# A change to a kernel

A Trainium2 kernel in raw Bass. Each change is traced through the code before it is run; then its result is given, and at the end why.

## The inputs

From the reference program:

~~~python
D_MODEL = 1024
BATCH = 1
SEQ = 256
DEPTH = 2
HEAD_DIM = 64
CONV_CH = 512
CONV_WIDTH = 31
WB_HEADS = 8
WB_KV_HEADS = 2
WINDOW = 128
BLOCK = 128
NA_HEADS = 8
GRID_W = 64
NA_KH_MAX = 8
NA_KW = 16
REL_BUCKETS = 32
REL_MAX_DIST = 128
D_FF = 2816
N_EXPERTS = 8
TOP_K = 2
D_FF_EXPERT = 3584
N_DENSE = (DEPTH + 1) // 2
N_MOE = DEPTH // 2
EPS = 1e-6
NEG_INF = -1e30
A_IN = 2 * CONV_CH
B_Q = WB_HEADS * HEAD_DIM
B_KV = WB_KV_HEADS * HEAD_DIM
C_W = NA_HEADS * HEAD_DIM
GATE_COLS = 3 * D_MODEL
IN_COLS = A_IN + B_Q + 2 * B_KV + 3 * C_W + GATE_COLS
SPLITS = (A_IN, A_IN + B_Q, A_IN + B_Q + B_KV, A_IN + B_Q + 2 * B_KV, A_IN + B_Q + 2 * B_KV + 3 * C_W)
kernel_name = "hybrid_conv_window_neighbourhood_moe_encoder"
_drawn_inputs = setup_inputs
def setup_inputs(seed: int = 0) -> dict:
    key = jax.random.key(seed)
    ks = iter(jax.random.split(key, 40))
    def nrm(shape, scale):
        return jax.random.normal(next(ks), shape, jnp.float32) * scale
    def gain(shape):
        return 1.0 + nrm(shape, 0.02)
    D = D_MODEL
    return {
        "x": nrm((BATCH, SEQ, D), 1.0),
        "t5_rel_bias": nrm((REL_BUCKETS, WB_HEADS), 0.1),
        "attn_norm_g": gain((DEPTH, D)),
        "w_in": nrm((DEPTH, D, IN_COLS), D ** -0.5),
        "gate_b": nrm((DEPTH, GATE_COLS), 0.02),
        "conv_dw_w": nrm((DEPTH, CONV_WIDTH, CONV_CH), CONV_WIDTH ** -0.5),
        "conv_dw_b": nrm((DEPTH, CONV_CH), 0.02),
        "conv_ln_g": gain((DEPTH, CONV_CH)),
        "conv_ln_b": nrm((DEPTH, CONV_CH), 0.02),
        "conv_w_out": nrm((DEPTH, CONV_CH, D), CONV_CH ** -0.5),
        "wb_qn_g": gain((DEPTH, HEAD_DIM)),
        "wb_kn_g": gain((DEPTH, HEAD_DIM)),
        "wb_sink": nrm((DEPTH, WB_HEADS), 0.5),
        "wb_w_out": nrm((DEPTH, B_Q, D), B_Q ** -0.5),
        "na_qn_g": gain((DEPTH, HEAD_DIM)),
        "na_kn_g": gain((DEPTH, HEAD_DIM)),
        "na_rpb": nrm((DEPTH, 2 * NA_KH_MAX - 1, 2 * NA_KW - 1, NA_HEADS), 0.1),
        "na_w_out": nrm((DEPTH, C_W, D), C_W ** -0.5),
        "w_o": nrm((DEPTH, D, D), D ** -0.5),
        "ffn_norm_g": gain((DEPTH, D)),
        "ffn_w1": nrm((N_DENSE, D, D_FF), D ** -0.5),
        "ffn_w3": nrm((N_DENSE, D, D_FF), D ** -0.5),
        "ffn_w2": nrm((N_DENSE, D_FF, D), D_FF ** -0.5),
        "moe_w_router": nrm((N_MOE, D, N_EXPERTS), D ** -0.5),
        "moe_b_router": nrm((N_MOE, N_EXPERTS), 0.01),
        "moe_w1": nrm((N_MOE, N_EXPERTS, D, D_FF_EXPERT), D ** -0.5),
        "moe_w3": nrm((N_MOE, N_EXPERTS, D, D_FF_EXPERT), D ** -0.5),
        "moe_w2": nrm((N_MOE, N_EXPERTS, D_FF_EXPERT, D), D_FF_EXPERT ** -0.5),
    }
def setup_inputs(seed=0):
    import zlib
    import numpy as np
    out = dict(_drawn_inputs(seed))
    spreads = {}
    factors = {'gate_b': 3.722,
     'wb_qn_g': 5.755,
     'wb_kn_g': 5.197,
     'wb_sink': 8.0,
     'na_qn_g': 4.851,
     'na_kn_g': 3.565,
     'moe_b_router': 3.459}
    for name, (base, spread) in spreads.items():
        noise = np.random.default_rng([zlib.crc32(name.encode()), seed]).standard_normal(out[name].shape)
        drawn = base * np.exp(spread * noise) if base else spread * noise
        out[name] = __import__('jax').numpy.asarray(drawn.astype(out[name].dtype))
    for name, factor in factors.items():
        out[name] = (out[name] * factor).astype(out[name].dtype)
    return out
~~~

## The kernel

This version passes the check below. Parts that the changes do not touch are left out, as marked.

~~~python
from contextlib import ExitStack
import concourse.bass as bass
import numpy as np
from concourse import mybir
F32 = mybir.dt.float32
F32R = mybir.dt.float32r
I32 = mybir.dt.int32
U32 = mybir.dt.uint32
ALU = mybir.AluOpType
ACT = mybir.ActivationFunctionType
AX = mybir.AxisListType
P = 128
D = 1024
S = 256
KT = D // P
DEPTH = 2
CONV_CH = 512
TAPS = 31
PAD = TAPS // 2
HD = 64
HEADS = 8
# ... lines 22 to 26 left out
E = 8
# ... lines 28 to 30 left out
RPB_W = 2 * GRID_W - 1
# ... lines 32 to 39 left out
CON = {"ident": 0, "ones": 128, "blk": 256, "eps": 384, "eps64": 385, "namask": 386, "tri": 450, "iota": 578, "iota8": 834}
NCON = 842
NKEEP = 450
CHUNK = 2048
PIECE = 1024
NRAW = 6
NSPL = 4
LEAD = NSPL
TAPS_PER_PIECE = 4
FFJ = [4] * (D_FF // 512) + ([D_FF % 512 // P] if D_FF % 512 else [])
EJ = D_FFE // 512
# ... lines 51 to 58 stand in the diff
    w += [gate("B", 0), gate("B", 1), out("B", 0), out("B", 1), gate("C", 0), gate("C", 1), out("C", 0), out("C", 1),
          gate("A", 0), gate("A", 1), out("A", 0), out("A", 1)]
# ... lines 61 to 70 left out
SHAPE = {key: (nk, ncol) for key, _, _, nk, _, ncol in BLOCKS}
FIRST = {}
NPIECES = 0
for _key, _, _, _nk, _, _nc in BLOCKS:
    FIRST[_key] = NPIECES
# ... lines 76 to 78 left out
    nk, ncol = SHAPE[key]
# ... lines 80 to 93 left out
ACT_EVAC = [b[0] for b in BLOCKS if b[0][1][:1] in "gbcf" and b[0][1][:2] not in ("f3", "f2")]
DVE_EVAC = [b[0] for b in BLOCKS if b[0] not in ACT_EVAC and b[0][1][:2] not in ("f2", "wo")]
def block_steps(key, mid=()):
    return [("half0", key), ("half1", key), ("evac", key)] if not mid else \
        [("half0", key)] + list(mid) + [("half1", key), ("evac", key)]
# ... lines 99 to 123 stand in the diff
                use.append(((l, f"o{key[1]}"), "dve"))
# ... lines 125 to 132 stand in the diff
    def fire(self, ins, key):
        self.n += 1
        assert self.order[key] == self.n, (key, self.order[key], self.n)
        ins.then_inc(self.sem, 1)
    def wait(self, eng, key):
        eng.wait_ge(self.sem, self.order[key])
def build_trunk(nc, A):
    with ExitStack() as ctx:
        def sb(name, cols, dt=F32, parts=P):
            return ctx.enter_context(nc.sbuf_tensor(name, [parts, cols], dt))
        def sem(name):
            return ctx.enter_context(nc.semaphore(name))
        def signal(name, order):
            return Signal(sem(name), order)
# ... lines 147 to 149 left out
        xT = sb("xT", KT * S)
# ... lines 151 to 153 left out
        merged = sb("merged", KT * S)
        conv = sb("conv", PIECE)
        gates = sb("gates", 2 * PIECE)
        big = sb("big", KT * S)
        vpad = sb("vpad", 4 * (S + 2 * PAD))
        qk = sb("qk", 14 * S)
        vB = sb("vB", 2 * P)
# ... lines 161 to 171 stand in the diff
        eps = con[:, CON["eps"]:CON["eps"] + 1]
        eps64 = con[:, CON["eps64"]:CON["eps64"] + 1]
# ... lines 174 to 184 left out
        def tile(t, m, w=S):
            return t[:, m * S:m * S + w]
# ... lines 187 to 189 left out
        Q = {"bq": 0, "bk": 4, "swap": 5, "cq": 6, "ck": 10}
# ... lines 191 to 193 left out
        par_loaded, con_loaded, tab_loaded = sem("par_loaded"), sem("con_loaded"), sem("tab_loaded")
        x_loaded = [sem(f"x_loaded{i}") for i in range(2)]
        ext_written, ext_psum, erev_ready, moe_con = sem("ext_written"), sem("ext_psum"), sem("erev_ready"), sem("moe_con")
        bias_loaded = [sem(f"bias_loaded{i}") for i in range(HEADS)]
        pad_zeroed = sem("pad_zeroed")
        L = range(DEPTH)
        act_evac, dve_evac = signal("act_evac", ACT_EVAC), signal("dve_evac", DVE_EVAC)
        aux_done = signal("aux_done", [k for k, _ in AUX if k[1][0] != "o"])
        x_ready = signal("x_ready", [(l, n, i) for l, n in ((0, "rms2"), (1, "rms1"), (1, "rms2")) for i in range(4)])
        aux_act = signal("aux_act", [k for k, w in AUX if w == "act"])
        aux_dve = signal("aux_dve", [k for k, w in AUX if w == "dve"])
        norms = [(l, n) for l in L for n in ("rms1", "rms2")]
        squared = signal("squared", [k + (i,) for k in norms for i in range(4)])
        h_ready = signal("h_ready", [k + (i,) for k in norms for i in range(4)])
# ... lines 208 to 220 stand in the diff
        g_hi, g_lo = signal("g_hi", range(len(FFJ))), signal("g_lo", range(len(FFJ)))
        dve_step = sem("dve_step")
# ... lines 223 to 243 left out
        def evacuated(eng, key):
            if key[1].startswith("wo"):
                x_ready.wait(eng, (key[0], "rms2", 2 * int(key[1][2]) + 1))
            else:
                (act_evac if key in act_evac.order else dve_evac).wait(eng, key)
# ... lines 249 to 253 left out
        def _(sp):
            def load_chunk(c, dst_view, src, when=None):
                if when is not None:
                    sp.wait_ge(lo_ready, when)
                sp.dma_start(dst_view, src).then_inc(raw_loaded[c % NRAW], 16)
            def slot_view(c, nk):
                s = c % NRAW
# ... lines 261 to 266 stand in the diff
                rows = CHUNK // ncol
                for k in range(k0, k0 + nk, rows):
# ... lines 269 to 271 left out
            def expert_loads(b):
                first = NPIECES // 2 + b * E * EP // 2
                with sp.Fori(0, E) as e:
                    cc = 0
                    for w, j in EBLOCKS:
                        for half in range(2):
                            n = first + cc
                            sp.wait_ge(lo_ready, e * EP + 2 * (n - NRAW) + 2)
                            src = A["moe_" + w][0, bass.ds(e, 1)].rearrange("o (k p) c -> p (o k) c", p=P)
                            if w == "w2":
                                src = src[:, 4 * j + 2 * half:4 * j + 2 * half + 2, :]
                            else:
                                src = src[:, 4 * half:4 * half + 4, 512 * j:512 * j + 512]
                            sp.dma_start(slot_view(n, 2 if w == "w2" else 4), src).then_inc(raw_loaded[n % NRAW], 16)
# ... lines 286 to 296 left out
        def _(pool):
# ... lines 298 to 316 left out
            aux_dve.wait(pool, (DEPTH - 1, "s15"))
            pool.dma_start(con2, A["con"][:, NKEEP:NCON]).then_inc(moe_con, 16)
            pool.dma_start(wr.rearrange("p (k e) -> p k e", k=KT),
                           A["moe_w_router"][0].rearrange("(k p) e -> p k e", p=P)).then_inc(moe_con, 16)
        @block.scalar
        def _(sc):
            split = [0]
            def split_hi(p, slot, chunk, chunk_turn, used):
# ... lines 325 to 329 left out
                sc.activation(whi[:, slot * PIECE:(slot + 1) * PIECE], raw[:, r:r + PIECE], ACT.Copy).then_inc(hi_ready, 1)
            def split_through(p):
                while split[0] <= min(p, NPIECES - 1):
                    q = split[0]
                    split_hi(q, q % NSPL, q // 2, q // 2 // NRAW, q - NSPL + 1 if q >= NSPL else None)
                    split[0] += 1
            def banks(key):
# ... lines 337 to 346 stand in the diff
                    else:
                        x_ready.wait(sc, key + (i,))
# ... lines 349 to 360 stand in the diff
                    h_ready.wait(sc, key + (i,))
                    h_hi.fire(sc.activation(hhi[:, i * 512:(i + 1) * 512], merged[:, i * 512:(i + 1) * 512], ACT.Copy),
                              key + (i,))
            def evacuate(key):
# ... lines 365 to 381 left out
                if name == "g":
                    if l:
                        g_lo.wait(sc, len(FFJ) - 1)
                    sc.activation(gates[:, 0:512], b0[:], ACT.Sigmoid)
# ... lines 386 to 405 stand in the diff
                elif name == "cv":
                    sc.activation(vC[:, 0:512], b0[:], ACT.Copy)
                    act_evac.fire(sc.activation(vC[:, 512:1024], b1[:], ACT.Copy), key)
                elif name.startswith("g"):
                    br, half = "ABC".index(name[1]), int(name[2])
                    dve_evac.wait(sc, (l, {"B": "a", "C": f"B{half}", "A": f"C{half}"}[name[1]]))
                    for i in range(4):
                        ins = sc.activation(gates[:, half * 1024 + i * S:half * 1024 + (i + 1) * S],
                                            (b0, b1)[i // 2][:, (i % 2) * S:(i % 2 + 1) * S], ACT.Sigmoid,
                                            bias=pcol("gate_b", l * 24 + br * 8 + half * 4 + i))
# ... lines 416 to 424 left out
            def softmax_exp(key):
                l, g = key
                z = 24 * (g % 2)
                neg_max.wait(sc, key)
                for n in range(4):
                    v = big[:, (g % 2 * 4 + n) * S:(g % 2 * 4 + n + 1) * S]
                    ins = sc.activation(v, v, ACT.Exp, bias=stat[:, z + 4 + n:z + 5 + n], accum_out=stat[:, z + 8 + n:z + 9 + n])
# ... lines 432 to 437 stand in the diff
                    turned.wait(sc, (l, h))
                    if h >= 2:
                        pv_done.wait(sc, (l, h - 2))
                    pT_ready.fire(sc.activation(pT[:, (h % 2) * 512:(h % 2 + 1) * 512], bank[6 + h % 2][:], ACT.Copy), (l, h))
            def apply(key):
                l, g = key
                o = cact["B" if g < 4 else "C"] + (g % 4) * S
                pv_done.wait(sc, (l, 2 * g + 1))
                o_hi.fire(sc.activation(act[:, o:o + S], auxbank((l, f"o{g}"))[:, 0:S], ACT.Copy), (l, g))
# ... lines 447 to 477 stand in the diff
                            ins = sc.activation(v, v, ACT.Silu, scale=pcol("ln_g", l * 4 + i), bias=pcol("ln_b", l * 4 + i))
                        ln_silu.fire(ins, l)
                        ln_silu.wait(sc, l)
# ... lines 481 to 492 stand in the diff
                for i in range(2):
# ... lines 494 to 496 left out
            sc.activation(stat[:, 42:44], stat[:, 40:42], ACT.Exp).then_inc(e_top, 1)
# ... lines 498 to 504 left out
            def expert_split(b, e, q):
# ... lines 506 to 511 left out
                sc.activation(whi[:, s * PIECE:(s + 1) * PIECE], raw[:, r:r + PIECE], ACT.Copy).then_inc(hi_ready, 1)
# ... lines 513 to 562 left out
        def _(dv):
# ... lines 564 to 569 left out
            def own(ins):
                dv.wait_ge(dve_step, did(ins))
            def split_lo_at(slot, r):
                w = slice(slot * PIECE, (slot + 1) * PIECE)
                dv.tensor_tensor(wlo[:, w], raw[:, r:r + PIECE], whi[:, w].bitcast(F32), ALU.subtract).then_inc(lo_ready, 1)
            def split_through(p):
                while split[0] <= min(p, NPIECES - 1):
                    q = split[0]
                    dv.wait_ge(hi_ready, q + 1)
                    split_lo_at(q % NSPL, (q // 2 % NRAW) * CHUNK + (q % 2) * PIECE)
                    split[0] += 1
            def banks(key):
                return [bank[2 * PAIR[key]], bank[2 * PAIR[key] + 1]]
            def auxbank(key):
                return bank[4 + AUX_AT[key] % 2]
            def lo_of(dst, src, hi):
# ... lines 586 to 593 stand in the diff
                    w = slice(i * 512, (i + 1) * 512)
                    h_hi.wait(dv, key + (i,))
                    h_lo.fire(lo_of(hlo[:, w], merged[:, w], hhi[:, w]), key + (i,))
                split_here = key != (1, "rms2")
# ... lines 598 to 607 stand in the diff
            def conv_taps(l, n):
                for _ in range(n):
# ... lines 610 to 618 left out
                    else:
                        conv_step.wait(dv, (l, j - 1, mt))
# ... lines 621 to 623 left out
            def evacuate(key):
# ... lines 625 to 665 left out
                        x_ready.fire(dv.tensor_tensor(v, v, b[:], ALU.add), (l, "rms2", 2 * half + i))
                elif name.startswith("f3"):
                    j = int(name[3:])
                    act_evac.wait(dv, (0, f"f1_{j}"))
# ... lines 670 to 679 left out
                else:
# ... lines 681 to 695 stand in the diff
                if g >= 2:
                    turned.wait(dv, (l, 2 * g - 3))
                elif l:
                    turned.wait(dv, (l - 1, 15))
# ... lines 700 to 705 stand in the diff
                        own(dv.tensor_tensor(v, v, namask.unsqueeze(1).broadcast_to([P, 6, GRID_W]), ALU.add))
                    k = (l, f"s{h}")
                    aux_done.wait(dv, k)
# ... lines 709 to 715 left out
                aux_dve.wait(dv, (l, f"s{2 * g + 1}"))
                own(dv.tensor_reduce(stat[:, z:z + 4], big[:, zb * S:(zb + 4) * S].rearrange("p (n k) -> p n k", n=4), AX.X, ALU.max))
                if g < 4:
                    sink = pcol("sink", (l * HEADS + 2 * g) * 2, 4)
# ... lines 720 to 737 stand in the diff
                k = (l, f"o{g}")
                o_hi.wait(dv, key)
                aux_dve.fire(lo_of(act[:, o + 1024:o + 1024 + S], auxbank(k)[:, 0:S], act[:, o:o + S]), k)
# ... lines 741 to 748 stand in the diff
                            if name in CONV_BLOCKS:
                                conv_taps(l, TAPS_PER_PIECE)
# ... lines 751 to 766 stand in the diff
                        v = conv[:, :].rearrange("p (m t) -> p m t", m=4)
# ... lines 768 to 787 stand in the diff
            dv.tensor_tensor(erev, bank[6][0:HEADS, 0:511], emask, ALU.add).then_inc(erev_ready, 1)
            dv.wait_ge(par_loaded, 16)
            gain = stat[:, 80:84]
            for l in L:
# ... lines 792 to 798 stand in the diff
            own(dv.memset(posm, 0.0))
# ... lines 800 to 913 left out
            dv.tensor_copy(stat[:, 93:94], stat[:, 93:94]).then_inc(acc_final, 1)
        @block.tensor
        def _(pe):
            def auxbank(key):
                return bank[4 + AUX_AT[key] % 2]
            def aux_wait(key):
# ... lines 920 to 927 stand in the diff
                pe.matmul(out, ahi, blo, start=False, stop=False, skip_group_check=True)
# ... lines 929 to 932 left out
            def project(key, todo):
                l, name = key
                nk, ncol = SHAPE[key]
                tiles = ncol // P
# ... lines 937 to 943 left out
                else:
# ... lines 945 to 948 left out
                    out = lambda mt: b[mt // 2][:, (mt % 2) * S:(mt % 2 + 1) * S]
# ... lines 950 to 968 stand in the diff
                        h_lo.wait(pe, (l, "m", k // 4))
                    vhi, vlo = piece_view(p, ncol)
                    for kk in range(PIECE // ncol):
                        first, last = k == 0, k == nk - 1
                        if name.startswith("f2"):
                            first, last = first and name == "f2_0", last and key == (0, f"f2_{len(FFJ) - 1}")
# ... lines 975 to 983 left out
                        if name != "cv":
                            for mt in range(tiles if name != "bkv" else 1):
                                c = slice(mt * P, (mt + 1) * P)
# ... lines 987 to 1000 stand in the diff
                off = 64 * (h % 2)
# ... lines 1002 to 1009 left out
            def turn(l, h):
# ... lines 1011 to 1013 left out
                elif l:
                    x_ready.wait(pe, (1, "rms1", 3))
# ... lines 1016 to 1022 left out
            def apply(l, h):
                k = (l, f"o{h // 2}")
                if h % 2 == 0:
                    aux_wait(k)
# ... lines 1027 to 1036 left out
            def walk(todo):
                for kind, key in todo:
# ... lines 1039 to 1069 stand in the diff
                        probs.wait(pe, key)
                        for h in (2 * name, 2 * name + 1):
# ... lines 1072 to 1076 left out
            pe.matmul(bank[6][0:HEADS, 0:511], table, onehot, start=True, stop=True).then_inc(ext_psum, 1)
            pe.wait_ge(con_loaded, 16)
            walk(STEPS[0] + FFN_STEPS + STEPS[1])
            pe.wait_ge(moe_con, 32)
            h_ready.wait(pe, (1, "rms2", 3))
# ... lines 1082 to 1199 left out
    con = np.zeros((P, NCON), np.float32)
    con[:, CON["ident"]:CON["ident"] + P] = np.eye(P)
    con[:, CON["ones"]:CON["ones"] + P] = 1.0
    half = np.arange(P) // HD
# ... lines 1204 to 1226 left out
    con, onehot, emask = constants()
    tiles = lambda a, n: a.reshape(DEPTH, n, P).transpose(2, 0, 1).reshape(P, DEPTH * n)
    par = np.concatenate([
        tiles(v["attn_norm_g"], KT), tiles(v["ffn_norm_g"], KT), tiles(v["gate_b"], 24),
        v["conv_dw_w"].reshape(DEPTH, TAPS, 4, P).transpose(3, 0, 2, 1).reshape(P, -1),
        tiles(v["conv_dw_b"], 4), tiles(v["conv_ln_g"], 4), tiles(v["conv_ln_b"], 4),
        *[np.tile(v[n].T, (2, 1)) for n in ("wb_qn_g", "wb_kn_g", "na_qn_g", "na_kn_g")],
        np.tile(np.repeat(v["wb_sink"].reshape(1, -1), 2, axis=1), (P, 1)),
# ... lines 1235 to 1238 left out
    xT = v["x"].reshape(S, KT, P).transpose(2, 1, 0).reshape(P, KT * S)
# ... lines 1240 to 1252 left out
~~~

## The check

Each version is built for the chip and then run in the instruction-level simulator with its race detector on. The run must end, and the outputs must be finite and agree with the reference within bounds. A version can fail by a data race, a semaphore race, a deadlock, NaN or inf, wrong values, a read of memory that it has not written, or a refusal by the build. The simulator fills memory that was never written with NaN and refuses most reads of bytes that still belong to an earlier tile.

## Change 1, to the kernel above

~~~diff
--- before.py
+++ after.py
@@ -51,8 +51,8 @@
 EP = 3 * EJ * 4
 CREDIT = 8
 def mixer_blocks(l):
-    w = [("bq", "w_in", 0, 8, 1024, 512), ("bkv", "w_in", 0, 8, 1536, 256), ("g", "w_in", 0, 8, 512, 512),
-         ("a", "w_in", 0, 8, 0, 512), ("cq", "w_in", 0, 8, 1792, 512), ("ck", "w_in", 0, 8, 2304, 512),
+    w = [("g", "w_in", 0, 8, 512, 512), ("bkv", "w_in", 0, 8, 1536, 256), ("a", "w_in", 0, 8, 0, 512),
+         ("bq", "w_in", 0, 8, 1024, 512), ("cq", "w_in", 0, 8, 1792, 512), ("ck", "w_in", 0, 8, 2304, 512),
          ("cv", "w_in", 0, 8, 2816, 512)]
     gate = lambda b, c: (f"g{b}{c}", "w_in", 0, 8, 3328 + D * "ABC".index(b) + 512 * c, 512)
     out = lambda b, c: (f"{b}{c}", {"A": "conv_w_out", "B": "wb_w_out", "C": "na_w_out"}[b], 0, 4, 512 * c, 512)
@@ -99,25 +99,32 @@
 def steps(l):
     blk = lambda n, *mid: block_steps((l, n), mid)
     do = lambda kind, *n: [(kind, (l, x)) for x in n]
-    first = do("sumsq0", "rms1") + do("sumsq1", "rms1") + do("norm", "rms1")
+    norm = lambda n: do("roots", n) + do("spread", n) + do("norm", n)
     nxt = lambda g: do("turn", g) + (do("scores", g + 1) if g < 7 else [])
-    mid = lambda g: (do("probs", g + 1) if g < 7 else []) + do("apply", g)
-    return (first + blk("bq") + blk("bkv") + do("qsum", "bqs") + blk("g", *do("ksum", "bk0"))
-            + do("scores", 0) + blk("a", *do("probs", 0)) + nxt(0) + blk("cq", *mid(0)) + do("qsum", "cqs")
-            + nxt(1) + blk("ck", *mid(1)) + nxt(2) + blk("cv", *do("ksum", "ck0", "ck1"), *mid(2)) + do("ksum", "ck2", "ck3")
-            + do("turn", 3) + blk("gB0", *do("scores", 4), *do("apply", 3)) + do("probs", 4)
-            + nxt(4) + blk("gB1", *mid(4)) + nxt(5) + blk("B0", *do("apply", 5)) + blk("B1", *do("probs", 6))
-            + nxt(6) + blk("gC0", *mid(6)) + do("turn", 7) + blk("gC1", *do("apply", 7)) + blk("C0") + blk("C1")
-            + do("lnmean", "lnmean") + blk("gA0") + do("lnvar", "lnvar") + blk("gA1") + blk("A0") + blk("A1")
-            + blk("wo0") + blk("wo1", *do("sumsq0", "rms2")) + do("sumsq1", "rms2") + do("norm", "rms2"))
+    mid = lambda g: do("probs", g + 1) + do("apply", g)
+    first = [x for h in "01" for kind in ("square", "sumsq") for x in do(kind + h, "rms1")]
+    return (first + norm("rms1") + blk("g") + blk("bkv") + blk("a", *do("sums", "bks"), *do("roots", "bks"))
+            + do("spread", "bks") + do("norm", "bks") + blk("bq") + blk("cq", *do("sums", "bqs"), *do("roots", "bqs"), *do("scores", 0))
+            + do("probs", 0) + nxt(0) + do("sums", "cqs") + do("roots", "cqs") + blk("ck", *mid(0))
+            + nxt(1) + blk("cv", *do("sums", "cks"), *do("roots", "cks"), *mid(1))
+            + nxt(2) + blk("gB0", *mid(2)) + do("spread", "cks") + do("norm", "cks") + nxt(3) + blk("gB1", *mid(3))
+            + nxt(4) + blk("B0", *do("apply", 4)) + blk("B1", *do("probs", 5)) + nxt(5) + blk("gC0", *mid(5))
+            + nxt(6) + blk("gC1", *mid(6)) + nxt(7) + blk("C0", *do("apply", 7)) + blk("C1")
+            + do("lnmean", "lnmean") + blk("gA0") + do("sums", "ln") + do("roots", "ln") + do("spread", "ln") + do("norm", "ln")
+            + blk("gA1") + blk("A0") + blk("A1") + blk("wo0") + do("square0", "rms2") + blk("wo1", *do("sumsq0", "rms2"))
+            + do("square1", "rms2") + do("sumsq1", "rms2") + norm("rms2"))
 STEPS = {l: steps(l) for l in range(DEPTH)}
 FFN_STEPS = [x for b in ffn_blocks() for x in block_steps(b[0])]
 def aux_uses():
     use = []
     for l in range(DEPTH):
         for kind, key in STEPS[l]:
-            if kind in ("sumsq0", "qsum", "ksum", "lnmean", "lnvar"):
-                use.append((key, "dve" if kind == "lnmean" else "act"))
+            if kind in ("sumsq0", "sums"):
+                use.append((key, "act"))
+            if kind == "lnmean":
+                use.append((key, "dve"))
+            if kind == "spread":
+                use += [((l, key[1] + f"'{i}"), "norm") for i in range(2 if key[1] == "cks" else 1)]
             if kind == "scores":
                 use += [((l, f"s{2 * key[1] + i}"), "dve") for i in range(2)]
             if kind == "apply":
@@ -125,8 +132,8 @@
     return use
 AUX = aux_uses()
 AUX_AT = {key: n for n, (key, _) in enumerate(AUX)}
-CONV_BLOCKS = ["cq", "ck", "cv", "gB0", "gB1", "B0", "B1", "gC0", "gC1", "C0", "C1"]
-UNITS = ["bk0", "ck0", "ck1", "ck2", "ck3"]
+CONV_BLOCKS = ["bq", "cq", "ck", "cv", "gB0", "gB1", "B0", "B1", "gC0", "gC1", "C0", "C1"]
+ROWS = {"bqs": (48, 16), "cqs": (64, 16), "bks": (96, 4), "cks": (100, 16), "rms1": (116, 2), "rms2": (116, 2), "ln": (118, 2)}
 class Signal:
     def __init__(self, sem, order):
         self.sem, self.order, self.n = sem, {k: i + 1 for i, k in enumerate(order)}, 0
@@ -161,11 +168,10 @@
         vC = sb("vC", 2 * 512)
         pT = sb("pT", 2 * 2 * S)
         sq = sb("sq", 4 * S)
-        rst = sb("rst", 2 * S)
         bias = sb("bias", HEADS * 384)
         par = sb("par", NPAR)
         con = sb("con", NKEEP)
-        stat = sb("stat", 96)
+        stat = sb("stat", 120)
         bank = [ctx.enter_context(nc.psum_tensor(f"bank{i}", [P, 512], F32)) for i in range(8)]
         ext = nc.dram_tensor("bias_scratch", [HEADS, 511], F32, kind="Internal").ap()
         ident, ones, blk64 = (con[:, CON[n]:CON[n] + P] for n in ("ident", "ones", "blk"))
@@ -208,13 +214,14 @@
         split_keys = [x for l in L for x in [(l, "rms1", i) for i in range(4)] + [(l, "m", 0), (l, "m", 1)]
                       + ([(l, "rms2", i) for i in range(4)] if l == 0 else [])]
         h_hi, h_lo = signal("h_hi", split_keys), signal("h_lo", split_keys)
-        normed = signal("normed", [(l, u) for l in L for u in UNITS[:1] + ["swap"] + UNITS[1:]])
+        normed = signal("normed", [(l, u) for l in L for u in ("bks'0", "swap", "cks'0", "cks'1")])
+        root = signal("root", [key for l in L for kind, key in STEPS[l] if kind == "roots"])
         conv_step = signal("conv_step", [(l, j, m) for l in L for j in range(TAPS) for m in range(4)])
         ln_sq = signal("ln_sq", L)
         ln_scaled, ln_silu = signal("ln_scaled", L), signal("ln_silu", L)
         c_hi, c_lo = signal("c_hi", L), signal("c_lo", L)
         groups = [(l, g) for l in L for g in range(8)]
-        neg_max, exp_done, probs = signal("neg_max", groups), signal("exp_done", groups), signal("probs", groups)
+        neg_max, exp_done, den_ready, probs = (signal(n, groups) for n in ("neg_max", "exp_done", "den_ready", "probs"))
         heads = [(l, h) for l in L for h in range(16)]
         turned, pT_ready, pv_done = signal("turned", heads), signal("pT_ready", heads), signal("pv_done", heads)
         o_hi = signal("o_hi", groups)
@@ -261,6 +268,9 @@
                 return raw[:, s * CHUNK:(s + 1) * CHUNK].rearrange("p (k c) -> p k c", k=nk)
             for i in range(2):
                 sp.dma_start(xT[:, i * 1024:(i + 1) * 1024], A["xT"][:, i * 1024:(i + 1) * 1024]).then_inc(x_loaded[i], 16)
+                if i == 0:
+                    sp.dma_start(con[:, :], A["con"][:, 0:NKEEP]).then_inc(con_loaded, 16)
+            sp.dma_start(par[:, :], A["par"]).then_inc(par_loaded, 16)
             c = 0
             for n, (key, src, k0, nk, c0, ncol) in enumerate(BLOCKS):
                 l = key[0] if src not in ("ffn_w1", "ffn_w3", "ffn_w2") else 0
@@ -337,10 +347,16 @@
                 return [bank[2 * PAIR[key]], bank[2 * PAIR[key] + 1]]
             def auxbank(key):
                 return bank[4 + AUX_AT[key] % 2]
-            def std(key, w, n, dst):
+            def roots(key):
+                l, name = key
+                o, w = ROWS[name]
+                n = {"bks": HD, "cks": HD, "rms1": D, "rms2": D, "ln": CONV_CH}.get(name, 1)
                 aux_done.wait(sc, key)
-                aux_act.fire(sc.activation(dst, auxbank(key)[:, 0:w], ACT.Sqrt, scale=1.0 / n, bias=eps), key)
-            def sumsq(key, half):
+                aux_act.fire(sc.activation(stat[:, o:o + w], auxbank(key)[:, 0:w], ACT.Sqrt, scale=1.0 / n,
+                                           bias=eps64 if n == 1 else eps), key)
+                if key == (0, "rms1"):
+                    split_through(LEAD - 1)
+            def square(key, half):
                 for i in (2 * half, 2 * half + 1):
                     if key == (0, "rms1"):
                         sc.wait_ge(x_loaded[half], 16)
@@ -349,12 +365,6 @@
                     w = slice(i * 512, (i + 1) * 512)
                     squared.fire(sc.activation(big[:, w], xT[:, w], ACT.Square), key + (i,))
             def norm(key):
-                if key == (0, "rms1"):
-                    sc.wait_ge(con_loaded, 16)
-                    sc.wait_ge(par_loaded, 16)
-                std(key, S, D, rst[:, 0:S])
-                if key == (0, "rms1"):
-                    split_through(LEAD - 1)
                 if key == (1, "rms2"):
                     return
                 for i in range(4):
@@ -386,20 +396,16 @@
                     act_evac.fire(sc.activation(gates[:, 512:1024], b1[:], ACT.Sigmoid), key)
                 elif name in ("bq", "cq", "ck"):
                     base = Q[name] * S
-                    if name == "cq":
-                        aux_done.wait(sc, (l, "bk0"))
-                    if name == "ck":
-                        aux_done.wait(sc, (l, "cqs"))
-                    if name == "bq" and l:
-                        pv_done.wait(sc, (l - 1, 15))
-                    elif name == "bq":
-                        sc.wait_ge(ext_written, 16)
+                    aux_done.wait(sc, (l, {"bq": "bks'0", "cq": "bqs", "ck": "cqs"}[name]))
                     for i, b in enumerate((b0, b1)):
                         sc.activation(qk[:, base + i * 512:base + (i + 1) * 512], b[:], ACT.Copy)
                         ins = sc.activation(sq[:, i * 512:(i + 1) * 512], b[:], ACT.Square)
                     act_evac.fire(ins, key)
                 elif name == "bkv":
-                    aux_done.wait(sc, (l, "bqs"))
+                    if l:
+                        pv_done.wait(sc, (l - 1, 15))
+                    else:
+                        sc.wait_ge(ext_written, 16)
                     sc.activation(tile(qk, Q["bk"]), b0[:, 0:S], ACT.Copy)
                     sc.activation(sq[:, 0:S], b0[:, 0:S], ACT.Square)
                     act_evac.fire(sc.activation(vB[:, :], b1[:, 0:S], ACT.Copy), key)
@@ -432,6 +438,14 @@
                 if g < 4:
                     ins = sc.activation(stat[:, z + 16:z + 20], stat[:, z + 12:z + 16], ACT.Exp)
                 exp_done.fire(ins, key)
+            def probabilities(key):
+                l, g = key
+                den_ready.wait(sc, key)
+                for n in range(4):
+                    v = big[:, (g % 2 * 4 + n) * S:(g % 2 * 4 + n + 1) * S]
+                    den = 24 * (g % 2) + 8 + n
+                    ins = sc.activation(v, v, ACT.Copy, scale=stat[:, den:den + 1])
+                probs.fire(ins, key)
             def turn(key):
                 l, g = key
                 for h in (2 * g, 2 * g + 1):
@@ -447,31 +461,20 @@
             def walk(todo):
                 for kind, key in todo:
                     l, name = key
-                    if kind.startswith("sumsq"):
-                        sumsq(key, int(kind[-1]))
-                    elif kind == "norm":
+                    if kind.startswith("square"):
+                        square(key, int(kind[-1]))
+                    elif kind == "roots":
+                        roots(key)
+                    elif kind == "norm" and name[:3] == "rms":
                         norm(key)
                     elif kind.startswith("half"):
                         split_through(half_pieces(kind, key)[-1] + LEAD)
                     elif kind == "evac":
                         evacuate(key)
-                    elif kind == "qsum":
-                        aux_done.wait(sc, key)
-                        o = 48 if name == "bqs" else 64
-                        aux_act.fire(sc.activation(stat[:, o:o + 16], auxbank(key)[:, 0:16], ACT.Sqrt, bias=eps64), key)
-                    elif kind == "ksum":
-                        u = UNITS.index(name)
-                        if u >= 2:
-                            normed.wait(sc, (l, UNITS[u - 2]))
-                        elif u == 0:
-                            h_ready.wait(sc, (l, "rms1", 3))
-                        std(key, S, HD, rst[:, (u % 2) * S:(u % 2 + 1) * S])
                     elif kind == "lnmean":
                         aux_dve.wait(sc, key)
                         ln_sq.fire(sc.activation(sq[:, 0:1024], conv[:, :], ACT.Square), l)
-                    elif kind == "lnvar":
-                        normed.wait(sc, (l, "ck3"))
-                        std(key, S, CONV_CH, rst[:, 0:S])
+                    elif kind == "norm" and name == "ln":
                         ln_scaled.wait(sc, l)
                         for i in range(4):
                             v = tile(conv, i)
@@ -481,12 +484,14 @@
                         c_hi.fire(sc.activation(act[:, 0:1024], conv[:, :], ACT.Copy), l)
                     elif kind == "scores":
                         softmax_exp(key)
+                    elif kind == "probs":
+                        probabilities(key)
                     elif kind == "turn":
                         turn(key)
                     elif kind == "apply":
                         apply(key)
-            sc.dma_start(con[:, :], A["con"][:, 0:NKEEP]).then_inc(con_loaded, 16)
-            sc.dma_start(par[:, :], A["par"]).then_inc(par_loaded, 16)
+            sc.wait_ge(con_loaded, 16)
+            sc.wait_ge(par_loaded, 16)
             walk(STEPS[0] + FFN_STEPS + STEPS[1])
             for t in range(2):
                 sc.wait_ge(htok_done, t + 1)
@@ -586,8 +591,7 @@
                 return dv.tensor_tensor(dst, src, hi.bitcast(F32), ALU.subtract)
             def norm(key):
                 l, name = key
-                aux_act.wait(dv, key)
-                own(dv.reciprocal(rst[:, 0:S], rst[:, 0:S]))
+                aux_done.wait(dv, (l, name + "'0"))
                 if name == "rms2":
                     h_hi.wait(dv, (l, "m", 1))
                 def lo(i):
@@ -598,10 +602,13 @@
                 for i in range(4):
                     for k in (2 * i, 2 * i + 1):
                         g = pcol("attn_g" if name == "rms1" else "ffn_g", l * KT + k)
-                        ins = dv.scalar_tensor_tensor(tile(merged, k), tile(xT, k), g, rst[:, 0:S], ALU.mult, ALU.mult)
+                        ins = dv.scalar_tensor_tensor(tile(merged, k), tile(xT, k), g, auxbank((l, name + "'0"))[:, 0:S],
+                                                      ALU.mult, ALU.mult)
                     h_ready.fire(ins, key + (i,))
                     if split_here and i:
                         lo(i - 1)
+                        if key == (0, "rms1"):
+                            split_through(i - 1)
                 if split_here:
                     lo(3)
             taps = [0]
@@ -681,15 +688,11 @@
                     for i in range(4):
                         v = xT[:, i * 512:(i + 1) * 512]
                         x_ready.fire(dv.tensor_tensor(v, v, bank[4 + i][:], ALU.add), (1, "rms1", i))
-            def k_norm(key):
-                l, name = key
-                u = UNITS.index(name)
-                r = rst[:, (u % 2) * S:(u % 2 + 1) * S]
-                aux_act.wait(dv, key)
-                own(dv.reciprocal(r, r))
-                v = tile(qk, Q[name[:2]] + int(name[2]))
-                normed.fire(dv.scalar_tensor_tensor(v, v, gain[:, 2 * l + (name[0] == "c"):2 * l + (name[0] == "c") + 1], r,
-                                                    ALU.mult, ALU.mult), key)
+            def k_norm(l, name, first, n):
+                aux_done.wait(dv, (l, name))
+                v = qk[:, first * S:(first + n) * S]
+                g = gain[:, 2 * l + (name[0] == "c"):2 * l + (name[0] == "c") + 1]
+                normed.fire(dv.scalar_tensor_tensor(v, v, g, auxbank((l, name))[:, 0:n * S], ALU.mult, ALU.mult), (l, name))
             def scores(key):
                 l, g = key
                 z, zb = 24 * (g % 2), (g % 2) * 4
@@ -700,6 +703,8 @@
                 for i in range(2):
                     h = 2 * g + i
                     slot = h % HEADS
+                    if g % 4 == 0 and i == 0:
+                        root.wait(dv, (l, "bqs" if h < HEADS else "cqs"))
                     dv.wait_ge(bias_loaded[slot], 16 * (3 * l + (1 if h < HEADS else 3)))
                     if h >= HEADS:
                         v = bias[:, slot * 384:(slot + 1) * 384].rearrange("p (v c) -> p v c", v=6)
@@ -720,18 +725,14 @@
                     own(dv.tensor_tensor(stat[:, z:z + 4], stat[:, z:z + 4], sink, ALU.max))
                     own(dv.tensor_tensor(stat[:, z + 12:z + 16], sink, stat[:, z:z + 4], ALU.subtract))
                 neg_max.fire(dv.tensor_scalar(stat[:, z + 4:z + 8], stat[:, z:z + 4], -1.0, None, ALU.mult), key)
-            def probabilities(key):
+            def denominators(key):
                 l, g = key
-                z, zb = 24 * (g % 2), (g % 2) * 4
+                z = 24 * (g % 2)
                 exp_done.wait(dv, key)
                 den = stat[:, z + 8:z + 12]
                 if g < 4:
                     own(dv.tensor_tensor(den, den, stat[:, z + 16:z + 20], ALU.add))
-                own(dv.reciprocal(den, den))
-                for n in range(4):
-                    v = big[:, (zb + n) * S:(zb + n + 1) * S]
-                    ins = dv.tensor_scalar(v, v, stat[:, z + 8 + n:z + 9 + n], None, ALU.mult)
-                probs.fire(ins, key)
+                den_ready.fire(dv.reciprocal(den, den), key)
             def apply(key):
                 l, g = key
                 o = cact["B" if g < 4 else "C"] + (g % 4) * S
@@ -741,8 +742,25 @@
             def walk(todo):
                 for kind, key in todo:
                     l, name = key
-                    if kind == "norm":
+                    if kind == "norm" and name[:3] == "rms":
                         norm(key)
+                    elif kind == "roots":
+                        o, w = ROWS[name]
+                        aux_act.wait(dv, key)
+                        ins = dv.reciprocal(stat[:, o:o + w], stat[:, o:o + w])
+                        if name in ("bks", "cks"):
+                            own(ins)
+                            ins = dv.tensor_copy(sq[:, 0:w * HD].rearrange("p (n f) -> p n f", f=HD),
+                                                 stat[:, o:o + w].unsqueeze(2).broadcast_to([P, w, HD]))
+                        root.fire(ins, key)
+                    elif kind == "norm" and name == "bks":
+                        k_norm(l, "bks'0", Q["bk"], 1)
+                        normed.wait(dv, (l, "bks'0"))
+                        dv.tensor_copy(tile(qk, Q["swap"])[0:64], tile(qk, Q["bk"])[64:128])
+                        normed.fire(dv.tensor_copy(tile(qk, Q["swap"])[64:128], tile(qk, Q["bk"])[0:64]), (l, "swap"))
+                    elif kind == "norm" and name == "cks":
+                        for i in range(2):
+                            k_norm(l, f"cks'{i}", Q["ck"] + 2 * i, 2)
                     elif kind.startswith("half"):
                         for p in half_pieces(kind, key):
                             split_through(p + LEAD - 1)
@@ -751,16 +769,6 @@
                         split_through(p + LEAD)
                     elif kind == "evac":
                         evacuate(key)
-                    elif kind == "qsum":
-                        o = 48 if name == "bqs" else 64
-                        aux_act.wait(dv, key)
-                        own(dv.reciprocal(stat[:, o:o + 16], stat[:, o:o + 16]))
-                    elif kind == "ksum":
-                        k_norm(key)
-                        if name == "bk0":
-                            normed.wait(dv, key)
-                            dv.tensor_copy(tile(qk, Q["swap"])[0:64], tile(qk, Q["bk"])[64:128])
-                            normed.fire(dv.tensor_copy(tile(qk, Q["swap"])[64:128], tile(qk, Q["bk"])[0:64]), (l, "swap"))
                     elif kind == "lnmean":
                         conv_step.wait(dv, (l, TAPS - 1, 3))
                         aux_done.wait(dv, key)
@@ -768,20 +776,19 @@
                         mean = auxbank(key)[:, 0:S].unsqueeze(1).broadcast_to([P, 4, S])
                         ins = dv.scalar_tensor_tensor(v, mean, -1.0 / CONV_CH, v, ALU.mult, ALU.add)
                         aux_dve.fire(ins, key)
-                    elif kind == "lnvar":
-                        aux_act.wait(dv, key)
-                        own(dv.reciprocal(rst[:, 0:S], rst[:, 0:S]))
+                    elif kind == "norm" and name == "ln":
+                        aux_done.wait(dv, (l, "ln'0"))
                         v = conv[:, :].rearrange("p (m t) -> p m t", m=4)
-                        ln_scaled.fire(dv.tensor_tensor(v, v, rst[:, 0:S].unsqueeze(1).broadcast_to([P, 4, S]), ALU.mult), l)
+                        ln_scaled.fire(dv.tensor_tensor(v, v, auxbank((l, "ln'0"))[:, 0:S].unsqueeze(1).broadcast_to([P, 4, S]), ALU.mult), l)
                         c_hi.wait(dv, l)
                         c_lo.fire(lo_of(act[:, 1024:2048], conv[:, :], act[:, 0:1024]), l)
                     elif kind == "scores":
                         scores(key)
                     elif kind == "probs":
-                        probabilities(key)
+                        denominators(key)
                     elif kind == "apply":
                         apply(key)
-            own(dv.memset(stat[:, :], 0.0))
+            own(dv.memset(stat[:, 0:96], 0.0))
             dv.memset(vpad[:, :], 0.0).then_inc(pad_zeroed, 1)
             dv.wait_ge(tab_loaded, 48)
             dv.wait_ge(ext_psum, 1)
@@ -792,7 +799,6 @@
                 dv.tensor_tensor(gain[:, 2 * l:2 * l + 1], pcol("bq_g", l), pcol("bk_g", l), ALU.mult)
                 ins = dv.tensor_tensor(gain[:, 2 * l + 1:2 * l + 2], pcol("cq_g", l), pcol("ck_g", l), ALU.mult)
             own(ins)
-            split_through(LEAD - 1)
             walk(STEPS[0] + FFN_STEPS + STEPS[1])
             tokhalf = lambda t, w: slice(t * w, (t + 1) * w)
             dv.wait_ge(moe_con, 32)
@@ -920,8 +926,13 @@
                 n = AUX_AT[key]
                 if n >= 2:
                     k, who = AUX[n - 2]
-                    (aux_act if who == "act" else aux_dve).wait(pe, k)
-                if key in ((1, "rms1"), (1, "bqs")):
+                    if who == "norm":
+                        name = k[1].split("'")[0]
+                        {"rms1": h_ready, "rms2": h_ready, "ln": ln_scaled}.get(name, normed).wait(
+                            pe, (k[0], name, 3) if name[:3] == "rms" else k[0] if name == "ln" else k)
+                    else:
+                        (aux_act if who == "act" else aux_dve).wait(pe, k)
+                if key in ((1, "rms1"), (1, "rms1'0")):
                     x_ready.wait(pe, (1, "rms1", 3))
             def mm3(out, ahi, alo, bhi, blo, first, last):
                 pe.matmul(out, ahi, bhi, start=first, stop=False, skip_group_check=True)
@@ -950,19 +961,17 @@
                     if name[0] in "ABC":
                         o = cact[name[0]]
                         src_hi, src_lo = act[:, o:o + 1024], act[:, o + 1024:o + 2048]
-                        if todo[0] != FIRST[key]:
-                            pass
-                        elif name[0] == "A":
+                        if name[0] == "A":
                             c_lo.wait(pe, l)
-                        else:
-                            aux_dve.wait(pe, (l, "o3" if name[0] == "B" else "o7"))
                     else:
                         src_hi, src_lo = hhi, hlo
                 k = (todo[0] - FIRST[key]) * PIECE // ncol
                 for p in todo:
                     pe.wait_ge(lo_ready, p + 1)
-                    if name == "bq":
+                    if name == "g":
                         h_lo.wait(pe, (l, "rms1", k // 2))
+                    if name[0] in "BC":
+                        aux_dve.wait(pe, (l, f"o{4 * 'BC'.index(name[0]) + k + PIECE // ncol - 1}"))
                     if name.startswith("f1"):
                         h_lo.wait(pe, (l, "rms2", k // 2))
                     if name.startswith("wo"):
@@ -987,14 +996,43 @@
                                 ins = mm3(out(mt), vhi[:, kk, c], vlo[:, kk, c], shi, slo, first and mt % 2 == 0, last)
                         k += 1
                     ins.then_inc(piece_used, 1)
-            def reduce_rows(key, src, mats, n, part, gate_wait):
-                if part[0] == 0:
-                    aux_wait(key)
-                for i in part:
-                    gate_wait(i)
+            def reduce_rows(key, src, mats, n):
+                aux_wait(key)
+                for i in range(n):
+                    conv_step.wait(pe, (key[0], TAPS - 1, i))
                     ins = pe.matmul(auxbank(key)[:, 0:S], mats, src(i), start=i == 0, stop=i == n - 1)
-                if part[-1] == n - 1:
+                aux_done.fire(ins, key)
+            def sum_tokens(key, src, tiles, n):
+                for i in tiles:
+                    for t in range(2):
+                        ins = pe.matmul(auxbank(key)[:, t:t + 1], src[:, i * S + t * P:i * S + (t + 1) * P], ones[:, 0:1],
+                                        start=i == 0 and t == 0, stop=i == n - 1, skip_group_check=True)
+                if tiles[-1] == n - 1:
                     aux_done.fire(ins, key)
+            def sum_heads(key):
+                n = 1 if key[1] == "bks" else 4
+                for t in range(2):
+                    for i in range(n):
+                        o = 2 * (t * n + i)
+                        ins = pe.matmul(auxbank(key)[:, o:o + 2], sq[:, i * S + t * P:i * S + (t + 1) * P], blk64[:, ::HD],
+                                        start=True, stop=True, skip_group_check=True)
+                aux_done.fire(ins, key)
+            def spread(key):
+                l, name = key
+                o, w = ROWS[name]
+                n = max(w // 4, 1)
+                root.wait(pe, key)
+                for i in range(n):
+                    k = (l, f"{name}'{i // 2}")
+                    if i % 2 == 0:
+                        aux_wait(k)
+                    for t in range(2):
+                        c = o + t * w // 2 + (2 * i if w > 2 else 0)
+                        v = stat[:, c:c + 1].broadcast_to([P, P]) if w == 2 else sq[:, (c - o) * HD:(c - o + 2) * HD]
+                        ins = pe.matmul(auxbank(k)[:, (i % 2) * S + t * P:(i % 2) * S + (t + 1) * P], v, ident,
+                                        start=True, stop=True, skip_group_check=True)
+                    if i % 2 == 1 or i == n - 1:
+                        aux_done.fire(ins, k)
             def head_scores(l, h):
                 k = (l, f"s{h}")
                 aux_wait(k)
@@ -1039,31 +1077,28 @@
                     l, name = key
                     if kind.startswith("sumsq"):
                         half = int(kind[-1])
-                        reduce_rows(key, lambda i: tile(big, i), ones, KT, range(4 * half, 4 * half + 4),
-                                    lambda i: squared.wait(pe, key + (i // 2,)) if i % 2 == 0 else None)
+                        if half == 0:
+                            aux_wait(key)
+                        for i in (2 * half, 2 * half + 1):
+                            squared.wait(pe, key + (i,))
+                            sum_tokens(key, big, (2 * i, 2 * i + 1), KT)
                     elif kind.startswith("half"):
                         project(key, half_pieces(kind, key))
-                    elif kind == "qsum":
+                    elif kind == "sums" and name == "ln":
                         aux_wait(key)
-                        act_evac.wait(pe, (l, name[:2]))
-                        for t in range(2):
-                            for i in range(4):
-                                o = t * HEADS + 2 * i
-                                ins = pe.matmul(auxbank(key)[:, o:o + 2], sq[:, i * S + t * P:i * S + (t + 1) * P], blk64[:, ::HD],
-                                                start=True, stop=True, skip_group_check=True)
-                        aux_done.fire(ins, key)
-                    elif kind == "ksum":
-                        o = int(name[2])
-                        src = {"bk": "bkv", "ck": "ck"}[name[:2]]
-                        reduce_rows(key, lambda i: tile(sq, o), blk64, 1, range(1), lambda i: act_evac.wait(pe, (l, src)))
+                        ln_sq.wait(pe, l)
+                        sum_tokens(key, sq, range(4), 4)
+                    elif kind == "sums":
+                        aux_wait(key)
+                        act_evac.wait(pe, (l, {"bqs": "bq", "bks": "bkv", "cqs": "cq", "cks": "ck"}[name]))
+                        sum_heads(key)
+                    elif kind == "spread":
+                        spread(key)
                     elif kind == "lnmean":
-                        reduce_rows(key, lambda i: tile(conv, i), ones, 4, range(4),
-                                    lambda i: conv_step.wait(pe, (l, TAPS - 1, i)))
-                    elif kind == "lnvar":
-                        reduce_rows(key, lambda i: tile(sq, i), ones, 4, range(4), lambda i: ln_sq.wait(pe, l) if i == 0 else None)
+                        reduce_rows(key, lambda i: tile(conv, i), ones, 4)
                     elif kind == "scores":
                         g = name
-                        normed.wait(pe, (l, "swap" if g < 4 else "ck3"))
+                        normed.wait(pe, (l, "swap" if g < 4 else "cks'1"))
                         for h in (2 * g, 2 * g + 1):
                             head_scores(l, h)
                     elif kind == "turn":
~~~

### Trace

1. Hunks in order.
   - `mixer_blocks`: order becomes g, bkv, a, bq, cq, ck, cv.
   - `steps`, `aux_uses`: new kinds square, sums, roots, spread. Aux keys such as `bks'0` have user "norm".
   - `CONV_BLOCKS` gains bq. `ROWS` places statistics in `stat`.
   - Buffers: `rst` removed, `stat` 96 to 120 columns.
   - Signals: `normed` re-keyed; `root` and `den_ready` added.
   - SP loads con and par; ScalarE waits for both up front.
   - ScalarE: `std` becomes `roots`; evacuation waits moved; `probabilities` moved here from VectorE.
   - VectorE: norms read PSUM; `denominators`; roots expanded into `sq`; memset cut to 0:96; the early `split_through(LEAD - 1)` moved into `norm`.
   - TensorE: `aux_wait` by user, `sum_tokens`, `sum_heads`, `spread`, new waits for g and B/C.

2. Block order against step order. Steps give g, bkv, a, bq, cq, ck, cv, gB0, gB1, B0, B1, gC0, gC1, C0, C1, gA0, gA1, A0, A1, wo0, wo1. The weight list has the same order, so the `fire` assertions on `act_evac` and `dve_evac` hold. bkv is 8*256 = 2048 columns, one whole chunk, so chunk pairing survives.

3. Is every aux bank free when rewritten? Layer 0 uses run rms1, rms1'0, bks, bks'0, bqs, s0, s1, s2, s3, cqs, o0, s4, s5, cks, o1, s6, s7, o2, cks'0, cks'1, s8, s9. Key n waits for the user of n-2.
   - bks waits `aux_act` rms1; bks'0 waits `h_ready` (0,rms1,3), the last norm read of that bank.
   - s0 waits `normed` bks'0. s4 waits `aux_act` cqs. cks'0 waits s7, cks'1 waits o2, and s8 waits `normed` cks'0.
   - At the tail: o7, lnmean, ln, ln'0, rms2, rms2'0. rms2'0 waits `ln_scaled`.
   
   Every user lies in an earlier step, so no cycle. In layer 1 both banks were used by f2; `key in ((1, "rms1"), (1, "rms1'0"))` covers one of each parity.

4. Signal orders. `aux_act` fires in `roots`, in the order rms1, bks, bqs, cqs, cks, ln, rms2, which is AUX order for "act". `root` is built from the same steps. `normed` fires bks'0, swap, cks'0, cks'1 as listed. `aux_done` for rms fires at sumsq1, with no aux key between sumsq0 and sumsq1.

5. `sum_tokens` accumulation. At i=0, t=0 `start` is true; t=1 writes column 1 with start false. The PSUM page says first_mm clears the written bits of the whole bank on the touched quadrants, so column 1 overwrites. At i=1..7 both columns add. For rms2 the group stays open across wo1's second half, but projections use the pair banks and no aux key intervenes. Values: output row m is the sum over features for token m. Correct.

6. `sum_heads` and `spread`. cks: n=4, o = 2*(4t+i), 0 to 14, filling 16 columns. VectorE expands to `sq[:, 0:1024]`, exactly the 1024 columns of `sq`. Spread i=3, t=1: c-o = 8+6 = 14, slice 896:1024, output columns 256+128..511 of cks'1. bks: c-o = 0 and 2, slices 0:128 and 128:256. Times the identity, each gives [feature, token]. For w=2, c = o+t, a column broadcast to 128 stationary columns; the output is stat[token] on every row. A zero-step later dimension keeps dim 0 as the partition, so the access-pattern rule is met.

7. Who overwrites `sq`? The bks expansion follows `aux_act`, which follows the sums that read `sq`. The next ScalarE write is bq's evacuation, waiting `aux_done` on `bks'0`, the spread. cq waits bqs, ck waits cqs. After the cks expansion cv writes only vC; the next ScalarE write of `sq` is lnmean's Square, gated by `aux_dve` lnmean, which follows the spread in TensorE order. Closed on ScalarE's side.

8. `stat`. Ranges 48:64, 64:80, gain 80:84, 96:100, 100:116, 116:118, 118:120 are disjoint and end at 120. The shortened memset avoids ScalarE's early write to 116:118. Are 96:120 read unwritten? Each is written by Sqrt, then inverted after `aux_act.wait`, then read after `root.wait` or, for the key roots, after `own`. VectorE's use of 48:80 in `scores` is guarded by `root.wait` at g=0 and g=4. The page on VectorE warns that same-engine read-after-write needs a semaphore; here both that wait and the `own` before the expansion supply it.

9. Probabilities on ScalarE. Exp writes `big`, `exp_done` fires on the last instruction, VectorE inverts den and fires `den_ready`, ScalarE waits and then reads both. That also closes ScalarE's own read after write. VectorE rewrites that half for g+2 after `turned` 2g+1, which follows `probs`. Copy with a [P,1] scale is within ACTIVATE's operands (scale pointer, immediate bias).

10. Could steps deadlock? ScalarE's turn g needs `pv_done` 2g-2 and 2g-1 from apply g-1. Apply 0 is in ck before turn 1; apply 4 in B0 before turn 5; apply 6 in gC1 before turn 7. TensorE B0: k=0 waits o1, k=2 waits o3, both earlier. C0: k=0 waits o5 (apply 5 in gC0); k=2 waits o7, and apply 7 sits between the halves. Each 4x512 block has two pieces, one per half.

11. Weight splits at the start. ScalarE splits pieces 0..3 in `roots` for (0,rms1), before `norm`. VectorE takes 0, 1, 2 at i=1..3 and piece 3 through `p + LEAD - 1` at g's first half. TensorE waits `lo_ready`. No circular wait: `h_ready` fires before each split.

12. Projection g waits `h_lo` for k//2 = 0, 1, 2, 3 at k = 0, 2, 4, 6. bkv is later and needs no new wait. `h_lo` i=3 comes from `lo(3)`.

13. Moved waits. `ext_written` and `pv_done` (l-1,15) now guard bkv, the first writer of qk, `sq` and vB; bq follows on ScalarE. But g's evacuation into `gates` now precedes `ext_written`. Whether `erev` lies in `gates` is in left-out lines; no printed line says so. TensorE's table read and VectorE's `erev` write precede g in any case.

14. PSUM operands: `norm`, `k_norm` and ln each take one PSUM input, the other from SBUF, so the one-PSUM-input rule holds. x, con and par: VectorE's `xT` read follows `aux_done`, which follows ScalarE's `x_loaded` wait; TensorE and ScalarE wait `con_loaded`, now raised only by SP.

15. Conv: bq comes after a, so `vpad` is filled by the same engine before the taps. The 31 taps simply finish earlier; the stop guard is left out, but surplus pieces existed before as well. Scores 4 wait `cks'1`, fired before them. For rms2, square0 follows wo0's evacuation, which supplies `x_ready` 0 and 1.

16. Weighing: no printed line yields a fault. The riskiest new access is the expansion of key roots into `sq`, closed against ScalarE's writes by `aux_done.wait(sc, ...)` on `bks'0` and by the lnmean chain. What remains is the unseen aliasing of step 13. The forecast is a pass.

Verdict before the run: it passes the check (chance of passing: 84 in 100).

### Result

The version passed the check.

## Why change 1 passed

A near version failed with a data race:

~~~text
RaceCondition: Single-core race (core 0)
WRITE(stat) without proper synchronization with prior op WRITE(stat) which is DVE instruction #1, but this WRITE is only synchronized with DVE instructions through #0.
Prior Instruction I-3048 : DVE Memset out=[dt.float32@stat_set:[[120, 128], [1, 120]]] mode=Const constant=0  update:S[dve_step]++1
Current Instruction I-931 : ACT Activation wait:S[aux_done]>=1 out=[dt.float32@stat_set+116:[[120, 128], [1, 2]]] in=[dt.float32@bank4_set:[[512, 128], [1, 2]], dt.float32@con_set+384:[[450, 128], [1, 1]], 0.0009765625, 0] func=ActivationFunctionType.Sqrt  update:S[aux_act]++1
~~~

From that version to this one:

~~~diff
--- before.py
+++ after.py
@@ -789,5 +789,5 @@
                     elif kind == "apply":
                         apply(key)
-            own(dv.memset(stat[:, :], 0.0))
+            own(dv.memset(stat[:, 0:96], 0.0))
             dv.memset(vpad[:, :], 0.0).then_inc(pad_zeroed, 1)
             dv.wait_ge(tab_loaded, 48)
~~~

The first write to the new statistics columns is where this could most easily have broken. `ROWS` puts rms1 at (116, 2), and `roots` on ScalarE writes those columns with Sqrt after only `aux_done.wait(sc, key)`. The chain behind that wait is TensorE sums, ScalarE squares and DMA loads. VectorE signals nothing in it.

The near version ran `own(dv.memset(stat[:, :], 0.0))`, a write of all 120 columns. Its message names exactly this pair: the DVE Memset over [1, 120] and the ACT Sqrt at `stat_set+116`, waiting `S[aux_done]>=1` and synchronized with DVE only through #0. `own` makes VectorE alone wait on `dve_step`, so it orders nothing for ScalarE.

`dv.memset(stat[:, 0:96], 0.0)` removes the overlap. Columns 96 to 119 are then first written by Sqrt, in `roots`, and VectorE inverts them only after `aux_act.wait(dv, key)`, so nothing reads them unwritten.

Before the change `stat` had 96 columns and the rms root went to `rst`, so the full memset met no such early write. The row statistics still inside the memset, 48 to 79, are written by ScalarE only after projections that wait for VectorE's `h_lo` signals.

The deciding rule, that writes to the same bytes on two engines need a semaphore path, comes from the message and from the Trainium skill's overview (Architecture, The Big Picture). The effect on a chip was not run.

The trace in hindsight. The forecast was right. Step 8 decided it: "The shortened memset avoids ScalarE's early write to 116:118" is the exact pair of the near version's message. Step 16 ranked the `sq` expansion as the riskiest access, while the near run shows how little protects the `stat` columns; step 8 had already closed that. Steps 13 and 15 rested on left-out lines: where `erev` lies, and the stop in `conv_taps`. The pass settles both for the simulator, together with the aux-bank order of step 3 and the deadlock question of step 10. It settles nothing about the chip.

To carry over. When a change moves an early result of one engine into columns appended to a shared buffer, check whether another engine's start-up memset covers them and whether a semaphore path runs from that memset to the first write.
